# A change to a kernel

A Trainium2 kernel in Tile for eight cores. Each change is traced through the code before it is run; then its result is given, and at the end why.

## The inputs

From the reference program:

~~~python
D_MODEL = 1024
BATCH = 1
SEQ = 256
DEPTH = 1
CHUNK = 64
EPS = 1e-6
MLA_HEADS = D_MODEL // 128
MLA_NOPE = 64
MLA_ROPE = 32
MLA_V = 64
Q_LORA = D_MODEL // 4
KV_LORA = D_MODEL // 8
ROPE_THETA = 10000.0
Q_BLOCK = 128
CA_HEADS = D_MODEL // 128
CA_DIM = 64
CA_LEFT = 8
CA_BAND = (CA_LEFT + 1) * CHUNK
REL_MAX = 256
REL_SIZE = CHUNK + REL_MAX
MIX_WIDTH = MLA_HEADS * MLA_V + CA_HEADS * CA_DIM
IN_WIDTH = Q_LORA + KV_LORA + MLA_ROPE + 3 * CA_HEADS * CA_DIM
N_EXPERTS = 32
TOP_K = 4
D_EXPERT = D_MODEL
SWIGLU_LIMIT = 7.0
SWIGLU_ALPHA = 1.702
ROW_BLOCK = 256
kernel_name = 'hybrid_mla_chunkattn_moe'
_drawn_inputs = setup_float32
def setup_float32(seed: int = 0) -> dict:
    key = jax.random.key(0)
    ks = jax.random.split(key, 24)
    L, D, E, F = DEPTH, D_MODEL, N_EXPERTS, D_EXPERT
    nrm = lambda k, shape, s: jax.random.normal(k, shape, jnp.float32) * s
    gain = lambda k, shape: 1.0 + 0.02 * jax.random.normal(k, shape, jnp.float32)
    return {
        'x': nrm(ks[0], (BATCH, SEQ, D), 1.0),
        'c': nrm(ks[1], (BATCH, D), 1.0),
        'w_ada': nrm(ks[2], (L, D, 6 * D), D ** -0.5),
        'b_ada': nrm(ks[3], (L, 6 * D), 0.02),
        'g_pre_mix': gain(ks[4], (L, D)),
        'g_post_mix': gain(ks[5], (L, D)),
        'g_pre_ffn': gain(ks[6], (L, D)),
        'g_post_ffn': gain(ks[7], (L, D)),
        'w_in': nrm(ks[8], (L, D, IN_WIDTH), D ** -0.5),
        'g_q': gain(ks[9], (L, Q_LORA)),
        'w_qb': nrm(ks[10], (L, Q_LORA, MLA_HEADS * (MLA_NOPE + MLA_ROPE)), Q_LORA ** -0.5),
        'g_kv': gain(ks[11], (L, KV_LORA)),
        'w_kvb': nrm(ks[12], (L, KV_LORA, MLA_HEADS * (MLA_NOPE + MLA_V)), KV_LORA ** -0.5),
        'rel_bias': nrm(ks[13], (L, CA_HEADS, REL_SIZE), 0.5),
        'w_o': nrm(ks[14], (L, MIX_WIDTH, D), MIX_WIDTH ** -0.5),
        'w_router': nrm(ks[15], (L, D, E), D ** -0.5),
        'b_router': nrm(ks[16], (L, E), 0.01),
        'w_gu': nrm(ks[17], (L, E, D, 2 * F), D ** -0.5),
        'b_gu': nrm(ks[18], (L, E, 2 * F), 0.02),
        'w_down': nrm(ks[19], (L, E, F, D), F ** -0.5),
        'b_down': nrm(ks[20], (L, E, D), 0.02),
    }
def setup_float32(seed=0):
    import zlib
    import numpy as np
    out = dict(_drawn_inputs(seed))
    spreads = {}
    factors = {'g_post_ffn': 6.283, 'g_q': 3.543, 'b_gu': 6.095, 'b_down': 8.0}
    for name, (base, spread) in spreads.items():
        noise = np.random.default_rng([zlib.crc32(name.encode()), seed]).standard_normal(out[name].shape)
        drawn = base * np.exp(spread * noise) if base else spread * noise
        out[name] = __import__('jax').numpy.asarray(drawn.astype(out[name].dtype))
    for name, factor in factors.items():
        out[name] = (out[name] * factor).astype(out[name].dtype)
    return out
def setup_inputs():
    return {k: jnp.asarray(v).astype(jnp.bfloat16) for k, v in setup_float32(0).items()}
~~~

## The kernel

This version passes the check below. Parts that the changes do not touch are left out, as marked.

~~~python
import numpy as np
from concourse import bass, mybir
F32 = mybir.dt.float32
F16 = mybir.dt.float16
BF = mybir.dt.bfloat16
ALU = mybir.AluOpType
ACTF = mybir.ActivationFunctionType
AX = mybir.AxisListType
ET = mybir.EngineType
EPS = 1e-6
NS = 64
DEPTH = 3
WA, WB = 8, 3
def input_shard_spec():
    C = ("core_a", "core_b", "hbm")
    return {
        "w_ada": (None, None, C),
        "b_ada": (None, C),
        "rel_bias": (None, C, None),
        "w_qb": (None, None, C),
        "w_kvb": (None, None, C),
        "w_o": (None, None, C),
        "w_gu": (None, C, None, None),
        "b_gu": (None, C, None),
        "w_down": (None, C, None, None),
        "b_down": (None, C, None),
    }
def _tables():
    half = 16
    inv = 10000.0 ** (-np.arange(half, dtype=np.float64) / half)
    ang = np.arange(256, dtype=np.float64)[None, :] * inv[:, None]
    cos = np.concatenate([np.cos(ang)] * 2, 0)
    sin = np.concatenate([np.sin(ang)] * 2, 0)
    return np.concatenate([cos, sin], 0).astype(np.float32)
def kernel(tc, ins, outs):
    nc = tc.nc
    out = outs[0]
    G = [list(range(8))]
    V, S, T, P, SY = nc.vector, nc.scalar, nc.tensor, nc.gpsimd, nc.sync
    pid = nc.partition_id()
    from contextlib import ExitStack
    es = ExitStack()
    with es:
        cst = es.enter_context(tc.sbuf_pool(name="cst", bufs=1))
        wk = es.enter_context(tc.sbuf_pool(name="wk", bufs=1))
        wp = es.enter_context(tc.sbuf_pool(name="wp", bufs=1))
        esH = ExitStack()
        pH = esH.enter_context(tc.sbuf_pool(name="pH", bufs=1))
        esA = ExitStack()
        pA = esA.enter_context(tc.sbuf_pool(name="pA", bufs=1))
        def ct(shape, dt, name):
            return cst.tile(shape, dt, name=name)
        cur = [wk]
        OUT = {"ssx", "hT", "oT", "x", "xT", "gT", "modT", "rko", "go", "goT", "x1all", "g2", "e1", "aoall", "A2f", "r2", "r12", "bgT"}
        INA = {"cT", "wada", "bada", "gall", "xnT"}
        def wt(shape, dt, name):
            p = pH if name in ("hT", "xT") else wk if name in OUT else pA if name in INA else cur[0]
            return p.tile(shape, dt, name=name)
        identf = ct([128, 128], F32, "identf")
        P.memset(identf[:], 0.0)
        P.affine_select(out=identf[:], in_=identf[:], compare_op=ALU.not_equal, fill=1.0, base=0,
                        pattern=[[-1, 128]], channel_multiplier=1)
        identb = ct([128, 128], BF, "identb")
        V.tensor_copy(identb[:], identf[:])
        identh = ct([128, 128], F16, "identh")
# ... lines 66 to 75 left out
        P.affine_select(out=tri[:], in_=onesh[:], compare_op=ALU.is_gt, fill=0.0, base=0,
                        pattern=[[1, 128]], channel_multiplier=-1)
# ... lines 78 to 80 left out
        P.affine_select(out=selm[:], in_=onesf[0:48, :].rearrange("p (c t) -> p c t", t=16),
                        compare_op=ALU.is_equal, fill=0.0, base=-40, pattern=[[-1, 8], [0, 16]],
                        channel_multiplier=1)
        blk = ct([128, 8, 16], F32, "blk")
        t16 = ct([128, 8, 16], F32, "t16")
        P.affine_select(out=t16[:], in_=onesf[:].rearrange("p (c t) -> p c t", t=16), compare_op=ALU.is_equal,
                        fill=0.0, base=0, pattern=[[-16, 8], [-1, 16]], channel_multiplier=1)
        V.tensor_reduce(out=blk[:, 0, :], in_=t16[:].rearrange("p c t -> p t c"), axis=AX.X, op=ALU.add)
# ... lines 89 to 91 left out
        P.affine_select(out=skr[:], in_=onesh[0:64, 0:64], compare_op=ALU.is_equal, fill=0.0, base=0,
                        pattern=[[0, 2], [-1, 32]], channel_multiplier=1)
        skr2 = ct([64, 64], F16, "skr2")
        P.affine_select(out=skr2[:], in_=onesh[0:64, 0:64], compare_op=ALU.is_equal, fill=0.0, base=-32,
                        pattern=[[0, 2], [-1, 32]], channel_multiplier=1)
# ... lines 97 to 106 left out
        def rows(ap, n):
            return ap.rearrange("(k p) -> k p", p=128)
        stream = []
        def chain(i, depth):
            if len(stream) >= depth:
                tc.add_manual_dep(
                    i.ins,
                    stream[-depth].ins.name,
                    mybir.DependencyInfo(mybir.DependencyClass.Sync, mybir.DependencyReason.DATA),
                    reason="load depth",
                )
            stream.append(i)
        def ld(out, in_):
            chain(SY.dma_start(out=out, in_=in_), 5)
        cT = wt([128, 8], BF, "cT")
# ... lines 122 to 124 left out
        wada = wt([128, 8, 768], BF, "wada")
# ... lines 126 to 128 left out
        bada = wt([6, 128], BF, "bada")
# ... lines 130 to 148 left out
        BT = wt([128, 256], BF, "BT")
# ... lines 150 to 162 left out
        wr = wt([128, 8, 32], BF, "wr")
        ld(out=wr[:], in_=ins["w_router"][0].rearrange("(k p) n -> p k n", p=128))
        gall = wt([27, 128], BF, "gall")
        for r0, n, nm in ((0, 8, "g_pre_mix"), (8, 8, "g_pre_ffn"), (16, 8, "g_post_mix"), (24, 2, "g_q"), (26, 1, "g_kv")):
            P.dma_start(out=gall[r0 : r0 + n, :], in_=rows(ins[nm][0, :], n))
        brb = wt([128, 32], BF, "brb")
        brs = ins["b_router"][0, :]
        P.dma_start(out=brb[:], in_=bass.AP(brs.tensor, brs.offset, [[0, 128], [1, 32]]))
        gpf = ins["g_post_ffn"][0, :]
        gpo = wt([128, 128], BF, "gpo")
        P.dma_start(out=gpo[:], in_=bass.AP(gpf.tensor, gpf.offset, [[128, 8], [0, 16], [1, 128]]))
        bgr = wt([128, 128], BF, "bgr")
        V.memset(bgr[64:128, :], 0.0)
        P.dma_start(out=bgr[0:64, :], in_=ins["b_gu"][0].rearrange("e (m f) -> (e m) f", f=128))
        bdn = wt([4, 1024], BF, "bdn")
        P.dma_start(out=bdn[:], in_=ins["b_down"][0])
        wgu_t, wdn_t, parts = {}, {}, []
# ... lines 180 to 186 left out
        def weights(n, after=None):
            for _ in range(n):
                if not parts:
                    return
                kind, e, j, g, src = parts.pop(0)
                if kind == "gu":
                    if g == 0:
                        wgu_t[e, j] = wp.tile([128, 8, 2, 256], BF, tag="gu", bufs=11, name=f"gu{e}{j}")
                    i = SY.dma_start(out=wgu_t[e, j][:, :, g, :], in_=src)
                else:
                    wdn_t[e, j] = wp.tile([128, 2, 1024], BF, tag="dn", bufs=11, name=f"dn{e}{j}")
                    i = SY.dma_start(out=wdn_t[e, j][:], in_=src)
                if after is not None:
                    tc.add_manual_dep(
                        i.ins,
                        after.ins.name,
                        mybir.DependencyInfo(mybir.DependencyClass.Sync, mybir.DependencyReason.DATA),
                        reason="exchange first",
                    )
                chain(i, DEPTH)
# ... lines 207 to 215 left out
        cur[0] = pA
        xnT = wt([128, 8, 256], F32, "xnT")
        xT = wt([128, 8, 256], BF, "xT")
        modT = wt([128, 48], F32, "modT")
        e1 = wt([48, 128], F32, "e1")
        hT = wt([128, 8, 256], F16, "hT")
        gT = wt([128, 27], F32, "gT")
        A1 = wt([128, 8], F32, "A1")
        with tc.psum_pool(name="ps0", bufs=1) as ps:
# ... lines 225 to 234 left out
            pm = ps.tile([128, 6, 2], F32, name="pm")
# ... lines 236 to 241 left out
            pmr = ps.tile([6, 128], F32, name="pmr")
# ... lines 243 to 256 left out
            for t in range(2):
                pxt = ps.tile([128, 8, 128], BF, name="pxt", tag="pxt", bufs=2)
# ... lines 259 to 263 left out
                prb = ps.tile([128, 128], F32, name="prb", tag="prb", bufs=2)
# ... lines 265 to 269 left out
            pgl = ps.tile([128, 28], BF, name="pgl", tag="pgl")
            T.transpose(pgl[:, 0:27], gall[:], identb[0:27, 0:27])
            V.tensor_copy(gT[:], pgl[:, 0:27])
            pmt = ps.tile([128, 48], F32, name="pmt", tag="pmr")
# ... lines 274 to 282 left out
        esA.close()
        esB = ExitStack()
        cur[0] = esB.enter_context(tc.sbuf_pool(name="pB", bufs=1, reuse_waits="tile"))
        oT = wt([128, 256], F16, "oT")
        with tc.psum_pool(name="ps1", bufs=1, reuse_waits="tile") as ps:
            zkv = ps.tile([128, 2, 128], F32, name="zkv")
            zc = ps.tile([128, 2, 256], F32, name="zc")
# ... lines 290 to 309 left out
            zk = ps.tile([64, 256], F32, name="zk")
            for k in range(8):
                T.matmul(zk[:], lhsT=wkr[:, k, :], rhs=hT[:, k, :], start=(k == 0), stop=(k == 7))
            pq = ps.tile([128, 256], F32, name="pq", tag="pa", bufs=2)
# ... lines 314 to 319 left out
            pst = ps.tile([128, 2], F32, name="pst", tag="pst")
# ... lines 321 to 328 left out
            zqk = ps.tile([128, 256], F32, name="zqk")
# ... lines 330 to 333 left out
            pkt = ps.tile([128, 256], F16, name="pkt", tag="pa", bufs=2)
# ... lines 335 to 338 left out
            pk = ps.tile([128, 256], F32, name="pk", tag="pa", bufs=2)
# ... lines 340 to 346 left out
            zv = ps.tile([128, 2, 64], F32, name="zv")
# ... lines 348 to 351 left out
            pv = ps.tile([128, 2, 64], F32, name="pv", tag="pst")
# ... lines 353 to 358 left out
        with tc.psum_pool(name="ps2", bufs=1, reuse_waits="tile") as ps:
            pT = wt([128, 2, 2, 256], F16, "pT")
            po = ps.tile([128, 256], F32, name="po", tag="po")
            nm = wt([128, 2, 2], F32, "nm")
            sm = wt([128, 2, 2], F32, "sm")
            for t in range(2):
                w = 128 * (t + 1)
                ts_ = slice(t * 128, t * 128 + 128)
                for hd in (1, 0):
                    sp = ps.tile([128, 256], F32, name="sp", tag="sp", bufs=2)
# ... lines 369 to 386 left out
                    pp = ps.tile([128, 2, 128], F16, name="pp", tag="pp", bufs=2)
# ... lines 388 to 402 left out
            A2f = wt([128, 8], F32, "A2f")
            V.scalar_tensor_tensor(A2f[:], modT[:, 32:40], 1.0, gT[:, 8:16], ALU.add, ALU.mult)
            af = wt([128, 8], F32, "af")
            V.tensor_tensor(af[:], modT[:, 16:24], gT[:, 16:24], ALU.mult)
            aA = wt([128, 8], F32, "aA")
            V.tensor_tensor(aA[:], A2f[:], af[:], ALU.mult)
            dga = wt([128, 128], F32, "dga")
            V.tensor_scalar(dga[:], identf[:], af[:, bass.ds(pid, 1)], None, ALU.mult)
            pab = ps.tile([128, 128], F32, name="pab", tag="vec", bufs=2)
# ... lines 412 to 414 left out
            wru = wt([128, 32], F32, "wru")
            V.tensor_scalar(wru[:], wr[:, bass.ds(pid, 1), :].rearrange("p o e -> p (o e)"),
                            aA[:, bass.ds(pid, 1)], None, ALU.mult)
            wr2 = wt([128, 8, 32], F32, "wr2")
            V.tensor_tensor(wr2[:], wr[:], A2f[:].unsqueeze(2).to_broadcast([128, 8, 32]), ALU.mult)
            wrh = wt([128, 8, 64], F16, "wrh")
            V.tensor_copy(wrh[:, :, 0:32], wr2[:])
            V.tensor_tensor(wrh[:, :, 32:64], wr2[:], wrh[:, :, 0:32], ALU.subtract)
            pw = ps.tile([128, 2, 64], F32, name="pw", tag="vec", bufs=2)
# ... lines 424 to 427 left out
            W = wt([128, 2, 32], F32, "W")
            V.tensor_copy(W[:], pw[:, :, 0:32])
            V.tensor_tensor(W[:], pw[:, :, 32:64], W[:], ALU.add)
            wrf = wt([128, 8, 32], F32, "wrf")
            V.tensor_copy(wrf[:], wr[:])
            pc = ps.tile([128, 32], F32, name="pc", tag="vec", bufs=2)
            for k in range(8):
                T.matmul(pc[:], lhsT=modT[:, 24 + k : 25 + k].to_broadcast([128, 128]), rhs=wrf[:, k, :],
                         start=(k == 0), stop=(k == 7))
            Cb = wt([128, 32], F32, "Cb")
            V.tensor_tensor(Cb[:], pc[:], brb[:], ALU.add)
            pg2 = ps.tile([128, 128], F32, name="pg2", tag="vec", bufs=2)
# ... lines 440 to 446 left out
            po2 = ps.tile([128, 2, 128], F32, name="po2")
# ... lines 448 to 453 left out
            pot = ps.tile([128, 256], F32, name="pot", tag="po")
# ... lines 455 to 465 left out
            pu = ps.tile([128, 2, 32], F32, name="pu", tag="vec", bufs=2)
# ... lines 467 to 481 left out
            weights(len(parts), after=red)
            U = wt([128, 2, 32], F32, "U")
# ... lines 484 to 488 left out
            m2 = wt([128, 2], F32, "m2")
# ... lines 490 to 496 left out
            r12 = wt([128, 2], F32, "r12")
            V.tensor_tensor(r12[:], r1[:], r2[:], ALU.mult)
# ... lines 499 to 517 left out
            prk = ps.tile([128, 3, 32], F32, name="prk", tag="sp", bufs=2)
# ... lines 519 to 527 left out
            flg = ct([1, 16], mybir.dt.int32, "flg")
            cnt = ct([1, 6], F32, "cnt")
            V.tensor_copy(cnt[:, 0:4], prk[0:1, 2, bass.ds(pid * 4, 4)])
            V.tensor_tensor(cnt[:, 4:5], cnt[:, 0:1], cnt[:, 1:2], ALU.max)
            V.tensor_tensor(cnt[:, 5:6], cnt[:, 2:3], cnt[:, 3:4], ALU.max)
            V.tensor_scalar(flg[:, 0:6], cnt[:], 64.0, None, ALU.is_gt)
            V.tensor_scalar(flg[:, 8:12], cnt[:, 0:4], 128.0, None, ALU.is_gt)
# ... lines 535 to 543 left out
            pgt = ps.tile([4, 256], F16, name="pgt", tag="pp", bufs=2)
# ... lines 545 to 557 left out
        esH.close()
        wk2 = es.enter_context(tc.sbuf_pool(name="pD", bufs=1, reuse_waits="tile"))
        cur[0] = wk2
        CE = (ET.PE, ET.Activation, ET.DVE)
        with tc.psum_pool(name="ps3", bufs=1, reuse_waits="tile") as ps:
            def onehots(e0, ne, s0):
                n = ne * NS
                rb_ = rko[:, :, e0 : e0 + ne].unsqueeze(3).to_broadcast([128, 2, ne, NS])
                ib = iota[:, s0 : s0 + NS].unsqueeze(1).to_broadcast([128, ne, NS])
                eq = wk2.tile([128, 2, n], F16, name="eq", tag=f"eq{ne}", bufs=1)
                ohx = wk2.tile([128, 2, n], F16, name="ohx", tag=f"ohx{ne}", bufs=1)
                oha = wk2.tile([128, 2, n], F16, name="oha", tag=f"oha{ne}", bufs=1)
                pg = wk2.tile([128, 2, ne, 2, NS], F16, name="pg", tag=f"pg{ne}", bufs=1)
                for t in range(2):
                    V.tensor_tensor(eq[:, t, :].rearrange("p (e s) -> p e s", e=ne), ib, rb_[:, t], ALU.is_equal)
                    S.activation(out=ohx[:, t, :], in_=eq[:, t, :], func=ACTF.Copy, scale=r2[:, t : t + 1])
                    V.tensor_scalar(oha[:, t, :], eq[:, t, :], r12[:, t : t + 1], None, ALU.mult)
                for t in range(2):
                    for e in range(ne):
                        V.tensor_scalar(
                            pg[:, t, e, :, :],
                            eq[:, t, e * NS : (e + 1) * NS].unsqueeze(1).to_broadcast([128, 2, NS]),
                            go[:, t, e0 + e : e0 + e + 1], None, ALU.mult)
                return ohx, oha, pg
            def gather(ohx, oha, ne):
                n = ne * NS
                xe = wk2.tile([128, 8, n], F16, name="xe", tag=f"xe{ne}", bufs=1)
                for kk in range(8):
                    ks = slice(kk * 128, (kk + 1) * 128)
                    px = ps.tile([128, n], F32, name="px", tag="h", bufs=2)
                    for t in range(2):
                        T.matmul(px[:], lhsT=x[:, t, ks], rhs=ohx[:, t, :], start=(t == 0), stop=False)
                    for t in range(2):
                        T.matmul(px[:], lhsT=aoall[:, t, ks], rhs=oha[:, t, :], start=False, stop=(t == 1))
                    if kk % 2 == 0:
                        S.activation(out=xe[:, kk, :], in_=px[:], func=ACTF.Identity,
                                     scale=A2f[:, kk : kk + 1], bias=modT[:, 24 + kk : 25 + kk])
                    else:
                        V.tensor_scalar(xe[:, kk, :], px[:], A2f[:, kk : kk + 1], modT[:, 24 + kk : 25 + kk],
                                        ALU.mult, ALU.add)
                return xe
            def gates_T(pg, e, nm_, tag, bufs):
                pgp = ps.tile([128, 256], F16, name="pgp", tag="y", bufs=2)
                for t in range(2):
                    T.transpose(pgp[:, t * 128 : (t + 1) * 128], pg[:, t, e, :, :].rearrange("p a s -> p (a s)"),
                                identh[:])
                pgT = wk2.tile([128, 256], F16, name=nm_, tag=tag, bufs=bufs)
                S.copy(pgT[:], pgp[:])
                return pgT
            ohx, oha, pg = onehots(0, 4, 0)
            xe = gather(ohx, oha, 4)
            pgTs = [gates_T(pg, e, f"pgT{e}", f"pgT{e}", 1) for e in range(4)]
            acc = [ps.tile([128, 1024], F32, name=f"acc{t}") for t in range(2)]
# ... lines 611 to 614 left out
            def expert(e, xe, c0, pgT, last):
                py = ps.tile([128, 512], F32, name="py", tag="y", bufs=2)
                for j in range(4):
                    hp = ps.tile([128, 4, NS], F32, name="hp", tag="h", bufs=2)
                    gu = wgu_t[e, j]
                    for g in range(2):
                        for i in range(2):
                            m = e * 16 + g * 8 + j * 2 + i
                            T.matmul(hp[:, g * 2 + i, :], lhsT=bgr[:],
                                     rhs=identb[:, m : m + 1].to_broadcast([128, NS]), start=True, stop=False)
                            for k in range(8):
                                T.matmul(hp[:, g * 2 + i, :], lhsT=gu[:, k, g, i * 128 : (i + 1) * 128],
                                         rhs=xe[:, k, c0 : c0 + NS], start=False, stop=(k == 7))
                    gt = wk2.tile([128, 2, NS], F32, name="gt", tag="gt", bufs=2)
                    V.tensor_scalar(gt[:], hp[:, 0:2, :], 7.0, None, ALU.min)
                    th = wk2.tile([128, 2, NS], F32, name="thx", tag="thx", bufs=2)
                    S.activation(out=th[:], in_=gt[:], func=ACTF.Tanh, scale=0.851)
                    up = wk2.tile([128, 2, NS], F32, name="up", tag="up", bufs=2)
                    V.tensor_scalar(up[:], hp[:, 2:4, :], 7.0, -7.0, ALU.min, ALU.max)
                    V.scalar_tensor_tensor(gt[:], th[:], 1.0, gt[:], ALU.add, ALU.mult)
                    ac = wk2.tile([128, 2, NS], F16, name="ac", tag="ac", bufs=3)
                    V.scalar_tensor_tensor(ac[:], up[:], 1.0, gt[:], ALU.add, ALU.mult)
                    for i in range(2):
                        for n in range(2):
                            T.matmul(py[n * NS : (n + 1) * NS, :], lhsT=ac[:, i, :],
                                     rhs=wdn_t[e, j][:, i, n * 512 : (n + 1) * 512],
                                     start=(j == 0 and i == 0), stop=(j == 3 and i == 1))
                y = wk2.tile([128, 512], F16, name="y", tag="ysb", bufs=2)
                S.activation(out=y[:, 0:256], in_=py[:, 0:256], func=ACTF.Copy, scale=0.5)
                V.tensor_scalar(y[:, 256:512], py[:, 256:512], 0.5, None, ALU.mult)
                for t in range(2):
                    for n in range(2):
                        T.matmul(acc[t][:, n * 512 : (n + 1) * 512], lhsT=pgT[n * NS : (n + 1) * NS, t * 128 : (t + 1) * 128],
                                 rhs=y[n * NS : (n + 1) * NS, :], start=False, stop=last)
            def overflow(e, s0):
                ohx, oha, pg = onehots(e, 1, s0)
                xo = gather(ohx, oha, 1)
                expert(e, xo, 0, gates_T(pg, 0, "pgTo", "pgTo", 1), False)
            def overflow_pair(p):
                anyf = nc.values_load(flg[0:1, 4 + p : 5 + p], engines=CE, min_val=0, max_val=1)
                with tc.If(anyf > 0, preferred_fallthrough_block=True, label=f"pair{p}"):
                    for e in (2 * p, 2 * p + 1):
                        f1 = nc.values_load(flg[0:1, e : e + 1], engines=CE, min_val=0, max_val=1)
                        with tc.If(f1 > 0):
                            overflow(e, 64)
                            f2 = nc.values_load(flg[0:1, 8 + e : 9 + e], engines=CE, min_val=0, max_val=1)
                            with tc.If(f2 > 0):
                                overflow(e, 128)
                                overflow(e, 192)
            for p in range(2):
                tc.mark_branch_hint_location(f"pair{p}", "LikelyTaken", engines=CE)
                if p == 0:
                    expert(0, xe, 0, pgTs[0], False)
                    expert(1, xe, NS, pgTs[1], False)
                else:
                    expert(2, xe, 2 * NS, pgTs[2], False)
                overflow_pair(p)
            expert(3, xe, 3 * NS, pgTs[3], True)
            fs = wt([128, 2, 1024], BF, "fs")
            S.copy(fs[:, 0, :], acc[0][:])
            V.tensor_copy(fs[:, 1, :], acc[1][:])
            fr = wt([128, 8, 2, 128], BF, "fr")
# ... lines 677 to 683 left out
            pf = ps.tile([128, 256], F32, name="pf", tag="y", bufs=2)
# ... lines 685 to 694 left out
            pfs = ps.tile([128, 2], F32, name="pfs", tag="h", bufs=2)
# ... lines 696 to 702 left out
            fa = wt([128, 2, 1024], BF, "fa")
# ... lines 704 to 714 left out
~~~

## The check

Each version is built for the chip and then run in the instruction-level simulator with its race detector on. The run must end, and the outputs must be finite and agree with the reference within bounds. A version can fail by a data race, a semaphore race, a deadlock, NaN or inf, wrong values, a read of memory that it has not written, or a refusal by the build. The simulator fills memory that was never written with NaN and refuses most reads of bytes that still belong to an earlier tile. Tile gives a tile its slot at its first write; tiles of one tag take their slots in the order in which the code first writes them, while other ready work may be reordered; a deadlock over slots is found when the kernel is built. The race detector takes semaphore waits and drains, with what follows from them, as order. Queue order serves between TensorE's matmuls and transposes, except in the row-tile case below; on another engine it does not order a compute instruction's write after an earlier compute instruction's read, whatever the distance. It also counts as data races, when nothing orders them, two engines on one PSUM bank and 32-partition quadrant, reads included; two matmuls from different row tiles of one tiling mode into one bank and quadrant; and two Pool instructions in which different Q7 cores both read or both write the same 16 partitions, the cores being counted from each operand's start partition. A wait on an engine's compute instruction covers its earlier compute instructions. Most reads of SBUF or PSUM bytes last written under another tensor's name are refused, padding included.

## Change 1, to the kernel above

~~~diff
--- before.py
+++ after.py
@@ -8,7 +8,7 @@
 AX = mybir.AxisListType
 ET = mybir.EngineType
 EPS = 1e-6
-NS = 64
+NS = 128
 DEPTH = 3
 WA, WB = 8, 3
 def input_shard_spec():
@@ -44,17 +44,18 @@
         cst = es.enter_context(tc.sbuf_pool(name="cst", bufs=1))
         wk = es.enter_context(tc.sbuf_pool(name="wk", bufs=1))
         wp = es.enter_context(tc.sbuf_pool(name="wp", bufs=1))
-        esH = ExitStack()
-        pH = esH.enter_context(tc.sbuf_pool(name="pH", bufs=1))
+        esL = ExitStack()
+        pL = esL.enter_context(tc.sbuf_pool(name="pL", bufs=1))
         esA = ExitStack()
         pA = esA.enter_context(tc.sbuf_pool(name="pA", bufs=1))
         def ct(shape, dt, name):
             return cst.tile(shape, dt, name=name)
-        cur = [wk]
-        OUT = {"ssx", "hT", "oT", "x", "xT", "gT", "modT", "rko", "go", "goT", "x1all", "g2", "e1", "aoall", "A2f", "r2", "r12", "bgT"}
-        INA = {"cT", "wada", "bada", "gall", "xnT"}
+        cur = [pL]
+        OUT = {"modT", "rko", "go", "goT", "x1all", "g2", "A2f", "r2", "hx", "bgT", "bdn"}
+        INL = {"hT", "xT", "gT", "e1", "oT", "ssx", "bada", "brb", "gpo"}
+        INA = {"cT", "wada", "gall", "xnT"}
         def wt(shape, dt, name):
-            p = pH if name in ("hT", "xT") else wk if name in OUT else pA if name in INA else cur[0]
+            p = wk if name in OUT else pL if name in INL else pA if name in INA else cur[0]
             return p.tile(shape, dt, name=name)
         identf = ct([128, 128], F32, "identf")
         P.memset(identf[:], 0.0)
@@ -165,17 +166,6 @@
         gall = wt([27, 128], BF, "gall")
         for r0, n, nm in ((0, 8, "g_pre_mix"), (8, 8, "g_pre_ffn"), (16, 8, "g_post_mix"), (24, 2, "g_q"), (26, 1, "g_kv")):
             P.dma_start(out=gall[r0 : r0 + n, :], in_=rows(ins[nm][0, :], n))
-        brb = wt([128, 32], BF, "brb")
-        brs = ins["b_router"][0, :]
-        P.dma_start(out=brb[:], in_=bass.AP(brs.tensor, brs.offset, [[0, 128], [1, 32]]))
-        gpf = ins["g_post_ffn"][0, :]
-        gpo = wt([128, 128], BF, "gpo")
-        P.dma_start(out=gpo[:], in_=bass.AP(gpf.tensor, gpf.offset, [[128, 8], [0, 16], [1, 128]]))
-        bgr = wt([128, 128], BF, "bgr")
-        V.memset(bgr[64:128, :], 0.0)
-        P.dma_start(out=bgr[0:64, :], in_=ins["b_gu"][0].rearrange("e (m f) -> (e m) f", f=128))
-        bdn = wt([4, 1024], BF, "bdn")
-        P.dma_start(out=bdn[:], in_=ins["b_down"][0])
         wgu_t, wdn_t, parts = {}, {}, []
         for e in range(4):
             gu_src = ins["w_gu"][0, e].rearrange("(k p) (g f) -> p k g f", p=128, g=2)
@@ -184,6 +174,10 @@
                 for g in range(2):
                     parts.append(("gu", e, j, g, gu_src[:, :, g, j * 256 : (j + 1) * 256]))
                 parts.append(("dn", e, j, 0, dn_src[:, 2 * j : 2 * j + 2, :]))
+        def wtile(shape, kind, e, j):
+            if 11 <= e * 4 + j < 13:
+                return cur[0].tile(shape, BF, name=f"{kind}{e}{j}")
+            return wp.tile(shape, BF, tag=kind, bufs=11, name=f"{kind}{e}{j}")
         def weights(n, after=None):
             for _ in range(n):
                 if not parts:
@@ -191,10 +185,10 @@
                 kind, e, j, g, src = parts.pop(0)
                 if kind == "gu":
                     if g == 0:
-                        wgu_t[e, j] = wp.tile([128, 8, 2, 256], BF, tag="gu", bufs=11, name=f"gu{e}{j}")
+                        wgu_t[e, j] = wtile([128, 8, 2, 256], "gu", e, j)
                     i = SY.dma_start(out=wgu_t[e, j][:, :, g, :], in_=src)
                 else:
-                    wdn_t[e, j] = wp.tile([128, 2, 1024], BF, tag="dn", bufs=11, name=f"dn{e}{j}")
+                    wdn_t[e, j] = wtile([128, 2, 1024], "dn", e, j)
                     i = SY.dma_start(out=wdn_t[e, j][:], in_=src)
                 if after is not None:
                     tc.add_manual_dep(
@@ -221,6 +215,7 @@
         hT = wt([128, 8, 256], F16, "hT")
         gT = wt([128, 27], F32, "gT")
         A1 = wt([128, 8], F32, "A1")
+        bgT = wt([128, 64], F32, "bgT")
         with tc.psum_pool(name="ps0", bufs=1) as ps:
             cf = wt([128, 8], F32, "cf")
             V.tensor_copy(cf[:], cT[:])
@@ -254,6 +249,16 @@
                 S.activation(out=junk[:], in_=x[:, t, :], func=ACTF.Square, accum_out=ssx[:, t : t + 1])
             P.tensor_scalar(msx[:], ssx[:], 1.0 / 1024, EPS, ALU.mult, ALU.add)
             P.tensor_tensor(rx[:], msx[:], mhalf[:, 0:2], ALU.pow)
+            brb = wt([128, 32], BF, "brb")
+            brs = ins["b_router"][0, :]
+            P.dma_start(out=brb[:], in_=bass.AP(brs.tensor, brs.offset, [[0, 128], [1, 32]]))
+            gpf = ins["g_post_ffn"][0, :]
+            gpo = wt([128, 128], BF, "gpo")
+            P.dma_start(out=gpo[:], in_=bass.AP(gpf.tensor, gpf.offset, [[128, 8], [0, 16], [1, 128]]))
+            bgr = wt([64, 128], BF, "bgr")
+            P.dma_start(out=bgr[:], in_=ins["b_gu"][0].rearrange("e (m f) -> (e m) f", f=128))
+            bdn = wt([4, 1024], BF, "bdn")
+            P.dma_start(out=bdn[:], in_=ins["b_down"][0])
             for t in range(2):
                 pxt = ps.tile([128, 8, 128], BF, name="pxt", tag="pxt", bufs=2)
                 for k in range(8):
@@ -280,6 +285,30 @@
                 else:
                     S.activation(out=hT[:, k, :], in_=xnT[:, k, :], func=ACTF.Identity,
                                  scale=A1[:, k : k + 1], bias=modT[:, k : k + 1])
+            A2f = wt([128, 8], F32, "A2f")
+            V.scalar_tensor_tensor(A2f[:], modT[:, 32:40], 1.0, gT[:, 8:16], ALU.add, ALU.mult)
+            af = pL.tile([128, 8], F32, name="af")
+            V.tensor_tensor(af[:], modT[:, 16:24], gT[:, 16:24], ALU.mult)
+            aA = pL.tile([128, 8], F32, name="aA")
+            V.tensor_tensor(aA[:], A2f[:], af[:], ALU.mult)
+            dga = pL.tile([128, 128], F32, name="dga")
+            V.tensor_scalar(dga[:], identf[:], af[:, bass.ds(pid, 1)], None, ALU.mult)
+            wru = pL.tile([128, 32], F32, name="wru")
+            V.tensor_scalar(wru[:], wr[:, bass.ds(pid, 1), :].rearrange("p o e -> p (o e)"),
+                            aA[:, bass.ds(pid, 1)], None, ALU.mult)
+            wr2 = pL.tile([128, 8, 32], F32, name="wr2")
+            V.tensor_tensor(wr2[:], wr[:], A2f[:].unsqueeze(2).to_broadcast([128, 8, 32]), ALU.mult)
+            wrh = pL.tile([128, 8, 64], F16, name="wrh")
+            V.tensor_copy(wrh[:, :, 0:32], wr2[:])
+            V.tensor_tensor(wrh[:, :, 32:64], wr2[:], wrh[:, :, 0:32], ALU.subtract)
+            shh = pL.tile([128, 2, 8], F16, name="shh")
+            V.tensor_copy(shh[:, 0, :], modT[:, 24:32])
+            V.tensor_tensor(shh[:, 1, :], modT[:, 24:32], shh[:, 0, :], ALU.subtract)
+            pbg = ps.tile([128, 64], BF, name="pbg", tag="pgl")
+            T.transpose(pbg[:], bgr[:], identb[0:64, 0:64])
+            V.tensor_copy(bgT[:], pbg[:])
+            bgv = bgT[:].rearrange("p (e g m) -> p e g m", e=4, g=2)
+            V.tensor_scalar(bgv[:, :, 1, :], bgv[:, :, 1, :], 1.0, None, ALU.add)
         esA.close()
         esB = ExitStack()
         cur[0] = esB.enter_context(tc.sbuf_pool(name="pB", bufs=1, reuse_waits="tile"))
@@ -400,26 +429,10 @@
             with tc.collective(replica_groups=G, shared_outs=[oall[:]], sems=1) as cc:
                 inc = cc.remote_dma_broadcast_einops(oall[:], oT[:], remote_sem=cc.sems[0], repeat="R p f -> S p R f")
                 cc.wait_inc(cc.sems[0], inc, acquire=[oall[:]])
-            A2f = wt([128, 8], F32, "A2f")
-            V.scalar_tensor_tensor(A2f[:], modT[:, 32:40], 1.0, gT[:, 8:16], ALU.add, ALU.mult)
-            af = wt([128, 8], F32, "af")
-            V.tensor_tensor(af[:], modT[:, 16:24], gT[:, 16:24], ALU.mult)
-            aA = wt([128, 8], F32, "aA")
-            V.tensor_tensor(aA[:], A2f[:], af[:], ALU.mult)
-            dga = wt([128, 128], F32, "dga")
-            V.tensor_scalar(dga[:], identf[:], af[:, bass.ds(pid, 1)], None, ALU.mult)
             pab = ps.tile([128, 128], F32, name="pab", tag="vec", bufs=2)
             T.matmul(pab[:], lhsT=onesf[:], rhs=dga[:], start=True, stop=True)
             abc = wt([128, 128], F32, "abc")
             V.tensor_copy(abc[:], pab[:])
-            wru = wt([128, 32], F32, "wru")
-            V.tensor_scalar(wru[:], wr[:, bass.ds(pid, 1), :].rearrange("p o e -> p (o e)"),
-                            aA[:, bass.ds(pid, 1)], None, ALU.mult)
-            wr2 = wt([128, 8, 32], F32, "wr2")
-            V.tensor_tensor(wr2[:], wr[:], A2f[:].unsqueeze(2).to_broadcast([128, 8, 32]), ALU.mult)
-            wrh = wt([128, 8, 64], F16, "wrh")
-            V.tensor_copy(wrh[:, :, 0:32], wr2[:])
-            V.tensor_tensor(wrh[:, :, 32:64], wr2[:], wrh[:, :, 0:32], ALU.subtract)
             pw = ps.tile([128, 2, 64], F32, name="pw", tag="vec", bufs=2)
             for t in range(2):
                 for k in range(8):
@@ -428,12 +441,11 @@
             W = wt([128, 2, 32], F32, "W")
             V.tensor_copy(W[:], pw[:, :, 0:32])
             V.tensor_tensor(W[:], pw[:, :, 32:64], W[:], ALU.add)
-            wrf = wt([128, 8, 32], F32, "wrf")
-            V.tensor_copy(wrf[:], wr[:])
             pc = ps.tile([128, 32], F32, name="pc", tag="vec", bufs=2)
             for k in range(8):
-                T.matmul(pc[:], lhsT=modT[:, 24 + k : 25 + k].to_broadcast([128, 128]), rhs=wrf[:, k, :],
-                         start=(k == 0), stop=(k == 7))
+                for hl in range(2):
+                    T.matmul(pc[:], lhsT=shh[:, hl, k : k + 1].to_broadcast([128, 128]), rhs=wr[:, k, :],
+                             start=(k == 0 and hl == 0), stop=(k == 7 and hl == 1))
             Cb = wt([128, 32], F32, "Cb")
             V.tensor_tensor(Cb[:], pc[:], brb[:], ALU.add)
             pg2 = ps.tile([128, 128], F32, name="pg2", tag="vec", bufs=2)
@@ -479,13 +491,15 @@
             sv = stall[:].rearrange("p r (t s) -> p t s r", t=2)
             sg = wt([128, 2, 3], F32, "sg")
             red = V.tensor_reduce(out=sg[:], in_=sv[:, :, 32:35, :], axis=AX.X, op=ALU.add)
-            weights(len(parts), after=red)
+            weights(33 - WA - WB, after=red)
             U = wt([128, 2, 32], F32, "U")
             for t in range(2):
                 V.tensor_reduce(out=U[:, t, :], in_=sv[:, t, 0:32, :], axis=AX.X, op=ALU.add)
             r1 = wt([128, 2], F32, "r1")
             P.tensor_scalar(r1[:], sg[:, :, 0], 1.0 / 1024, EPS, ALU.mult, ALU.add)
             P.tensor_tensor(r1[:], r1[:], mhalf[:, 0:2], ALU.pow)
+            hx = wt([128, 2, 1024], F16, "hx")
+            V.scalar_tensor_tensor(hx[:, 0, :], aoall[:, 0, :], r1[:, 0:1], x[:, 0, :], ALU.mult, ALU.add)
             m2 = wt([128, 2], F32, "m2")
             P.tensor_tensor(m2[:], sg[:, :, 2], r1[:], ALU.mult)
             P.tensor_tensor(m2[:], m2[:], sg[:, :, 1], ALU.add)
@@ -494,8 +508,10 @@
             r2 = wt([128, 2], F32, "r2")
             P.tensor_scalar(r2[:], m2[:], 1.0 / 1024, EPS, ALU.mult, ALU.add)
             P.tensor_tensor(r2[:], r2[:], mhalf[:, 0:2], ALU.pow)
-            r12 = wt([128, 2], F32, "r12")
-            V.tensor_tensor(r12[:], r1[:], r2[:], ALU.mult)
+            V.scalar_tensor_tensor(hx[:, 1, 0:512], aoall[:, 1, 0:512], r1[:, 1:2], x[:, 1, 0:512], ALU.mult, ALU.add)
+            hq = wt([128, 512], F16, "hq")
+            P.tensor_scalar(hq[:], aoall[:, 1, 512:1024], r1[:, 1:2], None, ALU.mult)
+            P.tensor_tensor(hx[:, 1, 512:1024], hq[:], x[:, 1, 512:1024], ALU.add)
             Lg = wt([128, 2, 32], F32, "Lg")
             for t in range(2):
                 V.scalar_tensor_tensor(W[:, t, :], U[:, t, :], r1[:, t : t + 1], W[:, t, :], ALU.mult, ALU.add)
@@ -525,13 +541,16 @@
             V.scalar_tensor_tensor(rk[:], prk[:, 0:2, :], 1.0, msk[:], ALU.add, ALU.mult)
             rko = wt([128, 2, 4], F32, "rko")
             V.tensor_scalar(rko[:], rk[:, :, bass.ds(pid * 4, 4)], -1.0, None, ALU.add)
-            flg = ct([1, 16], mybir.dt.int32, "flg")
-            cnt = ct([1, 6], F32, "cnt")
-            V.tensor_copy(cnt[:, 0:4], prk[0:1, 2, bass.ds(pid * 4, 4)])
-            V.tensor_tensor(cnt[:, 4:5], cnt[:, 0:1], cnt[:, 1:2], ALU.max)
-            V.tensor_tensor(cnt[:, 5:6], cnt[:, 2:3], cnt[:, 3:4], ALU.max)
-            V.tensor_scalar(flg[:, 0:6], cnt[:], 64.0, None, ALU.is_gt)
-            V.tensor_scalar(flg[:, 8:12], cnt[:, 0:4], 128.0, None, ALU.is_gt)
+            flg = ct([1, 2], mybir.dt.int32, "flg")
+            cnt = ct([1, 4], F32, "cnt")
+            fg = ct([1, 6], F32, "fg")
+            V.tensor_copy(cnt[:], prk[0:1, 2, bass.ds(pid * 4, 4)])
+            cv = cnt[:].rearrange("o (p e) -> o e p", e=2)
+            V.tensor_tensor(fg[:, 0:2], cv[:, 0, :], cv[:, 1, :], ALU.max)
+            V.tensor_scalar(fg[:, 0:2], fg[:, 0:2], 128.0, 4.0, ALU.is_gt, ALU.mult)
+            V.tensor_scalar(fg[:, 2:4], cv[:, 1, :], 64.0, 2.0, ALU.is_gt, ALU.mult)
+            V.scalar_tensor_tensor(fg[:, 2:4], cv[:, 0, :], 64.0, fg[:, 2:4], ALU.is_gt, ALU.add)
+            V.tensor_tensor(flg[:], fg[:, 0:2], fg[:, 2:4], ALU.max)
             for t in range(2):
                 V.scalar_tensor_tensor(ex[:, t, :], ex[:, t, :], 1.0, msk[:, t, :], ALU.mult, ALU.mult,
                                        accum_out=gs[:, t : t + 1])
@@ -555,9 +574,10 @@
                                                     rearrange="R (S t) h d -> S (R t) h d")
                 cc.wait_inc(cc.sems[0], i2, acquire=[x1all[:]])
         esC.close()
-        esH.close()
+        esL.close()
         wk2 = es.enter_context(tc.sbuf_pool(name="pD", bufs=1, reuse_waits="tile"))
         cur[0] = wk2
+        weights(len(parts))
         CE = (ET.PE, ET.Activation, ET.DVE)
         with tc.psum_pool(name="ps3", bufs=1, reuse_waits="tile") as ps:
             def onehots(e0, ne, s0):
@@ -566,29 +586,23 @@
                 ib = iota[:, s0 : s0 + NS].unsqueeze(1).to_broadcast([128, ne, NS])
                 eq = wk2.tile([128, 2, n], F16, name="eq", tag=f"eq{ne}", bufs=1)
                 ohx = wk2.tile([128, 2, n], F16, name="ohx", tag=f"ohx{ne}", bufs=1)
-                oha = wk2.tile([128, 2, n], F16, name="oha", tag=f"oha{ne}", bufs=1)
-                pg = wk2.tile([128, 2, ne, 2, NS], F16, name="pg", tag=f"pg{ne}", bufs=1)
+                pg = wk2.tile([128, 2, n], F16, name="pg", tag=f"pg{ne}", bufs=1)
                 for t in range(2):
                     V.tensor_tensor(eq[:, t, :].rearrange("p (e s) -> p e s", e=ne), ib, rb_[:, t], ALU.is_equal)
                     S.activation(out=ohx[:, t, :], in_=eq[:, t, :], func=ACTF.Copy, scale=r2[:, t : t + 1])
-                    V.tensor_scalar(oha[:, t, :], eq[:, t, :], r12[:, t : t + 1], None, ALU.mult)
                 for t in range(2):
                     for e in range(ne):
-                        V.tensor_scalar(
-                            pg[:, t, e, :, :],
-                            eq[:, t, e * NS : (e + 1) * NS].unsqueeze(1).to_broadcast([128, 2, NS]),
-                            go[:, t, e0 + e : e0 + e + 1], None, ALU.mult)
-                return ohx, oha, pg
-            def gather(ohx, oha, ne):
+                        es_ = slice(e * NS, (e + 1) * NS)
+                        V.tensor_scalar(pg[:, t, es_], eq[:, t, es_], go[:, t, e0 + e : e0 + e + 1], None, ALU.mult)
+                return ohx, pg
+            def gather(ohx, ne):
                 n = ne * NS
                 xe = wk2.tile([128, 8, n], F16, name="xe", tag=f"xe{ne}", bufs=1)
                 for kk in range(8):
                     ks = slice(kk * 128, (kk + 1) * 128)
                     px = ps.tile([128, n], F32, name="px", tag="h", bufs=2)
                     for t in range(2):
-                        T.matmul(px[:], lhsT=x[:, t, ks], rhs=ohx[:, t, :], start=(t == 0), stop=False)
-                    for t in range(2):
-                        T.matmul(px[:], lhsT=aoall[:, t, ks], rhs=oha[:, t, :], start=False, stop=(t == 1))
+                        T.matmul(px[:], lhsT=hx[:, t, ks], rhs=ohx[:, t, :], start=(t == 0), stop=(t == 1))
                     if kk % 2 == 0:
                         S.activation(out=xe[:, kk, :], in_=px[:], func=ACTF.Identity,
                                      scale=A2f[:, kk : kk + 1], bias=modT[:, 24 + kk : 25 + kk])
@@ -596,84 +610,93 @@
                         V.tensor_scalar(xe[:, kk, :], px[:], A2f[:, kk : kk + 1], modT[:, 24 + kk : 25 + kk],
                                         ALU.mult, ALU.add)
                 return xe
-            def gates_T(pg, e, nm_, tag, bufs):
-                pgp = ps.tile([128, 256], F16, name="pgp", tag="y", bufs=2)
+            def gates_T(pg, e, name):
+                pgp = ps.tile([NS, 256], F16, name="pgp", tag="y", bufs=2)
                 for t in range(2):
-                    T.transpose(pgp[:, t * 128 : (t + 1) * 128], pg[:, t, e, :, :].rearrange("p a s -> p (a s)"),
-                                identh[:])
-                pgT = wk2.tile([128, 256], F16, name=nm_, tag=tag, bufs=bufs)
-                S.copy(pgT[:], pgp[:])
-                return pgT
-            ohx, oha, pg = onehots(0, 4, 0)
-            xe = gather(ohx, oha, 4)
-            pgTs = [gates_T(pg, e, f"pgT{e}", f"pgT{e}", 1) for e in range(4)]
+                    T.transpose(pgp[:, t * 128 : (t + 1) * 128], pg[:, t, e * NS : (e + 1) * NS], identh[:])
+                g1 = wk2.tile([128, 256], F16, name=f"pgT{name}", tag=f"pgT{name}", bufs=1)
+                S.copy(g1[:], pgp[:])
+                if name == "o":
+                    return g1, None
+                gd = wk2.tile([128, 256], F16, name=f"pgD{name}", tag=f"pgD{name}", bufs=1)
+                S.copy(gd[0:64, :], pgp[0:64, :])
+                V.tensor_copy(gd[64:128, :], pgp[0:64, :])
+                return g1, gd
+            ohx, pg = onehots(0, 4, 0)
+            xe = gather(ohx, 4)
+            pgTs = [gates_T(pg, e, f"{e}") for e in range(4)]
             acc = [ps.tile([128, 1024], F32, name=f"acc{t}") for t in range(2)]
             for t in range(2):
                 for n in range(2):
                     T.matmul(acc[t][:, n * 512 : (n + 1) * 512], lhsT=goT[:, t * 128 : (t + 1) * 128],
                              rhs=bdn[:, n * 512 : (n + 1) * 512], start=True, stop=False)
-            def expert(e, xe, c0, pgT, last):
-                py = ps.tile([128, 512], F32, name="py", tag="y", bufs=2)
+            def expert(e, xe, c0, pgT, w, last):
+                half = w == 64
+                if half:
+                    py = [ps.tile([128, 512], F32, name="py", tag="y", bufs=2)]
+                else:
+                    py = [ps.tile([128, 512], F32, name=f"py{n}", tag="y", bufs=2) for n in range(2)]
                 for j in range(4):
-                    hp = ps.tile([128, 4, NS], F32, name="hp", tag="h", bufs=2)
+                    hp = ps.tile([128, 4, w], F32, name="hp", tag="h", bufs=2)
                     gu = wgu_t[e, j]
                     for g in range(2):
                         for i in range(2):
-                            m = e * 16 + g * 8 + j * 2 + i
-                            T.matmul(hp[:, g * 2 + i, :], lhsT=bgr[:],
-                                     rhs=identb[:, m : m + 1].to_broadcast([128, NS]), start=True, stop=False)
                             for k in range(8):
                                 T.matmul(hp[:, g * 2 + i, :], lhsT=gu[:, k, g, i * 128 : (i + 1) * 128],
-                                         rhs=xe[:, k, c0 : c0 + NS], start=False, stop=(k == 7))
-                    gt = wk2.tile([128, 2, NS], F32, name="gt", tag="gt", bufs=2)
-                    V.tensor_scalar(gt[:], hp[:, 0:2, :], 7.0, None, ALU.min)
-                    th = wk2.tile([128, 2, NS], F32, name="thx", tag="thx", bufs=2)
+                                         rhs=xe[:, k, c0 : c0 + w], start=(k == 0), stop=(k == 7))
+                    gt = wk2.tile([128, 2, w], F32, name="gt", tag="gt", bufs=2)
+                    up = wk2.tile([128, 2, w], F32, name="up", tag="up", bufs=2)
+                    th = wk2.tile([128, 2, w], F32, name="thx", tag="thx", bufs=2)
+                    ac = wk2.tile([128, 2, w], F16, name="ac", tag="ac", bufs=3)
+                    for i in range(2):
+                        m = e * 16 + j * 2 + i
+                        V.tensor_scalar(gt[:, i, :], hp[:, i, :], bgT[:, m : m + 1], 7.0, ALU.add, ALU.min)
                     S.activation(out=th[:], in_=gt[:], func=ACTF.Tanh, scale=0.851)
-                    up = wk2.tile([128, 2, NS], F32, name="up", tag="up", bufs=2)
-                    V.tensor_scalar(up[:], hp[:, 2:4, :], 7.0, -7.0, ALU.min, ALU.max)
+                    for i in range(2):
+                        m = e * 16 + 8 + j * 2 + i
+                        V.tensor_scalar(up[:, i, :], hp[:, 2 + i, :], bgT[:, m : m + 1], 8.0, ALU.add, ALU.min)
                     V.scalar_tensor_tensor(gt[:], th[:], 1.0, gt[:], ALU.add, ALU.mult)
-                    ac = wk2.tile([128, 2, NS], F16, name="ac", tag="ac", bufs=3)
-                    V.scalar_tensor_tensor(ac[:], up[:], 1.0, gt[:], ALU.add, ALU.mult)
+                    V.scalar_tensor_tensor(ac[:], up[:], -6.0, gt[:], ALU.max, ALU.mult)
                     for i in range(2):
                         for n in range(2):
-                            T.matmul(py[n * NS : (n + 1) * NS, :], lhsT=ac[:, i, :],
-                                     rhs=wdn_t[e, j][:, i, n * 512 : (n + 1) * 512],
+                            o = py[0][n * 64 : (n + 1) * 64, :] if half else py[n][:]
+                            T.matmul(o, lhsT=ac[:, i, :], rhs=wdn_t[e, j][:, i, n * 512 : (n + 1) * 512],
                                      start=(j == 0 and i == 0), stop=(j == 3 and i == 1))
-                y = wk2.tile([128, 512], F16, name="y", tag="ysb", bufs=2)
-                S.activation(out=y[:, 0:256], in_=py[:, 0:256], func=ACTF.Copy, scale=0.5)
-                V.tensor_scalar(y[:, 256:512], py[:, 256:512], 0.5, None, ALU.mult)
+                y = wk2.tile([128, 1024], F16, name="y", tag="ysb", bufs=2)
+                if half:
+                    S.activation(out=y[:, 0:256], in_=py[0][:, 0:256], func=ACTF.Copy, scale=0.5)
+                    V.tensor_scalar(y[:, 256:512], py[0][:, 256:512], 0.5, None, ALU.mult)
+                else:
+                    S.activation(out=y[:, 0:512], in_=py[0][:], func=ACTF.Copy, scale=0.5)
+                    V.tensor_scalar(y[:, 512:1024], py[1][:], 0.5, None, ALU.mult)
                 for t in range(2):
                     for n in range(2):
-                        T.matmul(acc[t][:, n * 512 : (n + 1) * 512], lhsT=pgT[n * NS : (n + 1) * NS, t * 128 : (t + 1) * 128],
-                                 rhs=y[n * NS : (n + 1) * NS, :], start=False, stop=last)
-            def overflow(e, s0):
-                ohx, oha, pg = onehots(e, 1, s0)
-                xo = gather(ohx, oha, 1)
-                expert(e, xo, 0, gates_T(pg, 0, "pgTo", "pgTo", 1), False)
-            def overflow_pair(p):
-                anyf = nc.values_load(flg[0:1, 4 + p : 5 + p], engines=CE, min_val=0, max_val=1)
-                with tc.If(anyf > 0, preferred_fallthrough_block=True, label=f"pair{p}"):
-                    for e in (2 * p, 2 * p + 1):
-                        f1 = nc.values_load(flg[0:1, e : e + 1], engines=CE, min_val=0, max_val=1)
-                        with tc.If(f1 > 0):
-                            overflow(e, 64)
-                            f2 = nc.values_load(flg[0:1, 8 + e : 9 + e], engines=CE, min_val=0, max_val=1)
-                            with tc.If(f2 > 0):
-                                overflow(e, 128)
-                                overflow(e, 192)
+                        o = acc[t][:, n * 512 : (n + 1) * 512]
+                        ts_ = slice(t * 128, (t + 1) * 128)
+                        if half:
+                            hs = slice(n * 64, (n + 1) * 64)
+                            T.matmul(o, lhsT=pgT[1][hs, ts_], rhs=y[hs, 0:512], start=False, stop=last)
+                        else:
+                            T.matmul(o, lhsT=pgT[0][:, ts_], rhs=y[:, n * 512 : (n + 1) * 512], start=False, stop=last)
+            def run(e, tier):
+                if tier == 256:
+                    oo, po_ = onehots(e, 1, NS)
+                    xo = gather(oo, 1)
+                    expert(e, xo, 0, gates_T(po_, 0, "o"), NS, False)
+                expert(e, xe, e * NS, pgTs[e], min(tier, NS), e == 3)
+            TIERS = [(64, 64), (128, 64), (64, 128), (128, 128), (256, 256)]
             for p in range(2):
-                tc.mark_branch_hint_location(f"pair{p}", "LikelyTaken", engines=CE)
-                if p == 0:
-                    expert(0, xe, 0, pgTs[0], False)
-                    expert(1, xe, NS, pgTs[1], False)
-                else:
-                    expert(2, xe, 2 * NS, pgTs[2], False)
-                overflow_pair(p)
-            expert(3, xe, 3 * NS, pgTs[3], True)
-            fs = wt([128, 2, 1024], BF, "fs")
+                idx = {
+                    en: nc.values_load(flg[0:1, p : p + 1], engines=(en,), min_val=0, max_val=4) for en in CE
+                }
+                tc.switch_hint(idx, 5, f"pair{p}")
+                for a in tc.Switch(idx, 5, hint=f"pair{p}"):
+                    run(2 * p, TIERS[a][0])
+                    run(2 * p + 1, TIERS[a][1])
+            fs = wp.tile([128, 2, 1024], BF, tag="gu", bufs=11, name="fs")
             S.copy(fs[:, 0, :], acc[0][:])
             V.tensor_copy(fs[:, 1, :], acc[1][:])
-            fr = wt([128, 8, 2, 128], BF, "fr")
+            fr = wp.tile([128, 8, 2, 128], BF, tag="gu", bufs=11, name="fr")
             with tc.collective(replica_groups=G, shared_outs=[fr[:]], sems=1) as cc:
                 inc = 0
                 for h in range(2):
@@ -700,7 +723,7 @@
             fo = wt([128, 2, 128], BF, "fo")
             for h in range(2):
                 V.scalar_tensor_tensor(fo[:, h, :], ff[:, h, :], rf[:, h : h + 1], x1all[:, h, :], ALU.mult, ALU.add)
-            fa = wt([128, 2, 1024], BF, "fa")
+            fa = wp.tile([128, 2, 1024], BF, tag="gu", bufs=11, name="fa")
             with tc.collective(replica_groups=G, shared_outs=[fa[:]], sems=1) as cc:
                 inc = 0
                 for h in range(2):
~~~

### Trace

1. The hunks in order.
 - `NS` goes from 64 to 128. Pool `pH` becomes `pL`, and the start pool is `pL`. `OUT`, `INL` and `INA` are redrawn; `x`, `aoall`, `oT`, `gT`, `e1` and `ssx` leave `wk`.
 - Loads of `brb`, `gpo`, `bgr` and `bdn` move into ps0; `bgr` shrinks to [64,128].
 - `wtile` puts weight pairs 11 and 12 in `cur[0]`.
 - ps0 gains `A2f`, `af`, `aA`, `dga`, `wru`, `wr2`, `wrh`, `shh` and `bgT`, with `pbg` in tag `pgl`.
 - `pc` is summed from two F16 parts instead of F32.
 - The weight call after `red` takes 22 parts and the rest come after `pD` opens.
 - `hx` and `hq` are new; `r12` and `oha` go.
 - The flags become a 0..4 index; the experts go inside a five-way `tc.Switch`.
 - `fs`, `fr` and `fa` use tag `gu`.

2. Pool lifetimes. Which bytes die at `esL.close()` and are still read in ps3? The printed ps3 code reads `rko`, `go`, `goT`, `bdn`, `hx`, `A2f`, `modT`, `r2`, `bgT` and `x1all`, all named in `OUT`, so all are in `wk`. `identh` is a `ct` tile. `x` and `aoall` feed only the `hx` lines, which precede the close. `iota`, `mhalf` and the tail's operands are created or read in lines left out.

3. Bias transpose. `bgr` is allocated with `cur[0] = pA`, and `T.transpose(pbg[:], bgr[:], identb[0:64, 0:64])` reads it before `esA.close()`. Output [128,64] BF matches the input dtype, as a transpose needs, and a unit-step even run lands each element at its own place. Tag `pgl` has one slot; `pgl` is freed by the earlier `V.tensor_copy(gT[:], ...)`, so no cycle. Column m = e*16 + g*8 + chunk; `bgv` adds 1 to g=1 only.

4. SwiGLU values. Gate: min(h+b, 7), with m = e*16 + j*2 + i, from 0 to 7 for expert 0. Up: min(h+b+1, 8), then max -6, which equals clip(h+b,-7,7)+1. The old `+1.0` is gone from the last product. The halves `th+1` and the 0.5 scale are unchanged. These values agree.

5. Moved early vector work. `A2f` reads modT[:,32:40] and gT[:,8:16]. `gT` is written by a printed line, and the preceding `hT` loop already uses `modT`; the lines writing `modT` are partly left out. `wr` is loaded earlier into `pL`, which lives through ps2, where `wru` and `wrh` are consumed.

6. Router shift. `shh` holds modT[:,24:32] as F16 high plus F16 remainder, about 22 bits. Start is on k=0, hl=0 only, stop on k=7, hl=1: 16 matmuls in one group. F16 against BF already occurs in `x` by `ohx`. Expert choice should not move.

7. `hx`. Row t=0 and the first half of t=1 are on VectorE; columns 512:1024 of t=1 go through `hq` on Pool. All 2048 columns are written: 1024 + 512 + 512. Then (x + r1*ao)*r2 replaces x*r2 + ao*r1*r2, the same up to an F16 rounding. Pool touches no PSUM here, and both Pool instructions start at partition 0, so each core stays on its own partitions.

8. Weight counts. Each pair is 3 parts; 16 pairs make 48. If the left-out calls use WA and WB, 8 + 3 + 22 = 33, exactly pairs 0 to 10, filling 11 slots. The remaining 15 run with `cur[0] = wk2`: pairs 11 and 12 in `pD`, pairs 13, 14, 15 in slots 0, 1, 2 of `wp`.

9. Does the slot reuse deadlock? Pair 13 is expert 3, j=1; slot 0 belongs to expert 0, j=0, whose readers all sit in switch p=0. Switch p=0 needs pairs 0 to 7, all loaded. It ends, slots free, SY loads 13 to 15, and switch p=1 reads them. No load in the queue ahead of them depends on switch 1. `fs`, `fr` and `fa` follow as slots 3, 4 and 5, held by pairs 3, 4 and 5 of experts 0 and 1, also released after switch 0. Order within the tag matches code order, so no cycle appears.

10. `fr` in a recycled slot receives peers' writes. Could a peer write while this core still reads pair 4? The tile is a `shared_outs` of the collective, whose ready signals peers wait for; their dependence on the slot release is not in printed lines. No fault can be shown.

11. Index. `fg[:,0:2]` is 4 if either of a pair exceeds 128; `fg[:,2:4]` is (a>64) + 2(b>64). The max gives 0..4. TIERS 0..4 are (64,64), (128,64), (64,128), (128,128), (256,256). Counts 100 and 30 give 1, so (128,64). Counts 130 and 10 give max(4,1)=4. `max_val=4` fits. Tier 256 adds slots 128..255 via `onehots(e, 1, NS)`; the old code reached iota column 255 too.

12. PSUM in ps3. `px` [128,512] F32 is 2048 bytes, one bank; `hp` at w=128 is 4*128*4 = 2048, one bank. Tags h and y take two banks each, `acc` four: eight. `py0` and `py1` fill tag y; before them `pgp` is freed by its copies. `hp` groups run one after another, and a start clears bits, not finished data.

13. Half mode. `py[0][n*64...]` are column tiles 0 and 64 on separate quadrants. `y[:,0:512]` is fully written. Among the half-mode matmuls into `acc`, row tile 0 always goes to acc's first bank and row tile 64 to the second, so their two row tiles never share a bank. `gd[64:128]` duplicates slots 0:64 from pgp[0:64]; ScalarE and VectorE both read that bank. Under Tile same-bank accesses of two engines are serialized, and the Trainium skill's PSUM page makes that order necessary even between reads. In full mode K=128 with `pgT[0]`. The overflow's `None` is never used, because w is 128 there.

14. Space. `wp` is 11*(8192+4096) = 135168 bytes. Printed `pD` tiles: eq4, ohx4, pg4 6144; xe4 8192; gates 4096 + 512; single-expert set 1536 + 2048; gt, up, thx 6144; ac 1536; y 4096; `fo` 512; pairs 11 and 12 24576: 59392 bytes. Sum 194560 of about 212,800 usable, leaving about 18,300 for `cst`, `wk` and the left-out tail. `hx` and `bdn` take 6144 of it. The rest cannot be totalled. It is tight, and moving `fs`, `fr` and `fa` into freed slots saves 12288.

15. Weighing. No printed line gives a certain fault. Riskiest access: the late DMAs and `fs`/`fr` into slots read inside a switch, closed by slots 0 to 5 belonging only to experts 0 and 1, read in switch p=0. Remaining risks are space, then the switch's slot handling. The forecast is a pass.

Verdict before the run: it passes the check (chance of passing: 70 in 100).

### Result

The version passed the check.

## Why change 1 passed

A near version deadlocked:

~~~text
concourse.bass_interp.DeadlockException: Deadlock detected!
Core 0, ins I-393, BassTilePoolBoundary (release boundary of pool pA) from kernel.py::312 deadlocked waiting for instruction I-640, InstTensorTensor from kernel.py::450 to complete in instruction I-393
Core 0, ins I-393, BassTilePoolBoundary (release boundary of pool pA) from kernel.py::312 deadlocked waiting for instruction I-644, InstTensorTensor from kernel.py::454 to complete in instruction I-393
Core 0, ins I-393, BassTilePoolBoundary (release boundary of pool pA) from kernel.py::312 deadlocked waiting for instruction I-6158, BassTileRelease from test.py::544 to start in instruction I-393
[cut]
~~~

From that version to this one:

~~~diff
--- before.py
+++ after.py
@@ -53,5 +53,5 @@
         cur = [pL]
         OUT = {"modT", "rko", "go", "goT", "x1all", "g2", "A2f", "r2", "hx", "bgT", "bdn"}
-        INL = {"hT", "xT", "gT", "e1", "oT", "ssx", "bada"}
+        INL = {"hT", "xT", "gT", "e1", "oT", "ssx", "bada", "brb", "gpo"}
         INA = {"cT", "wada", "gall", "xnT"}
         def wt(shape, dt, name):
~~~

The weakest place is the set of tiles first created inside ps0, after `cur[0] = pA`. The change moves `brb` and `gpo` there, but `V.tensor_tensor(Cb[:], pc[:], brb[:], ALU.add)` stands in ps2, after `esA.close()`. What keeps them out of `pA` is `INL = {..., "bada", "brb", "gpo"}`: `wt` then takes them from `pL`, which closes only at `esL.close()`. In the earlier kernel both were created while `cur = [wk]`, so the question did not arise.

The near version lacks just those two names, so both tiles fell to `cur[0]`, that is `pA`. Its message says the release boundary of `pA`, I-393, waits for the InstTensorTensor I-640 and I-644 and for the start of a BassTileRelease, I-6158. Counted from the hunk headers, line 312 is `esA.close()` and line 450, I-640, is the `Cb` add; I-644, at line 454, is likely the reader of `gpo`, whose line is left out. Those readers come after the boundary: `Cb` comes from a pool opened after the close (`pB`, or the one that `esC` holds, whose opening is left out), so likely its space waits for that boundary, which closes the circle.

The rule, from the message and the code: a pool's boundary waits for the readers of its tiles, so a tile must not be in that pool if its reader after the close needs space from a later pool that waits for that boundary. The other tiles moved with them are safe: `bgr` is read by `pbg`'s transpose before the close, and `bdn` is in `OUT`.

The trace in hindsight. No step decided it. Step 3 tested `bgr` against `esA.close()`, yet no step tested `brb` and `gpo`, loaded beside it and read later; step 2 tested only `esL.close()`. Step 15's "Riskiest access: the late DMAs" is not where the near version broke: that was `pA`'s boundary.

Step 2 is false in "`x` and `aoall` feed only the `hx` lines": `x` is also read by the Square activation in ps0, likewise before the close.

The sums in steps 8, 12 and 14 recount right. Step 8 rested on left-out weight calls, steps 2 and 5 on left-out tail and `modT` lines, step 6 on the unprinted type of `x`.

The pass settles step 14's space and step 9's slot order, and step 10's peer writes for the simulator; on a chip, not run.

To carry over. When loads move past a line that changes the current pool, list each moved tile's last reader and check that the pool it now falls into is still open there; a reader after the close can deadlock the pool's boundary.
